# A change to a kernel

A Trainium2 kernel in Tile. Each change is traced through the code before it is run; then its result is given, and at the end why.

## The inputs

From the reference program:

~~~python
D_MODEL = 1024
BATCH = 1
SEQ = 512
DEPTH = 2
M_HEADS = 4
M_HEAD_DIM = 256
M_WIDTH = M_HEADS * M_HEAD_DIM
M_CHUNK = 128
CONV_WIDTH = 5
ATT_SLOTS = 8
ATT_HEAD_DIM = 64
ATT_PATTERNS = ((128, 1), (512, 4), (2048, 16))
N_PATTERNS = 3
ATT_HEADS = ATT_SLOTS * N_PATTERNS
ATT_WIDTH = ATT_HEADS * ATT_HEAD_DIM
ATT_OUT = ATT_SLOTS * ATT_HEAD_DIM
D_FF = -(-8 * D_MODEL // (3 * 256)) * 256
DN_ALPHA = (2 * DEPTH) ** 0.25
DN_BETA = (8 * DEPTH) ** -0.25
LN_EPS = 1e-5
NEG = -1e30
IN_SECTIONS = (2 * M_WIDTH, M_WIDTH, M_WIDTH, 4 * M_HEADS, 3 * ATT_WIDTH, 2 * D_MODEL)
N_IN = sum(IN_SECTIONS)
HEAD_DIM = 64
EPS = 1e-6
LRU_WIDTH = D_MODEL // 2
LRU_BLOCKS = 8
LRU_BLOCK = LRU_WIDTH // LRU_BLOCKS
LRU_CONV = 4
LRU_C = 8.0
SB_HEADS = 8
SB_WIDTH = SB_HEADS * HEAD_DIM
Q_BLOCK = 128
N_EVEN_SPLITS = 5
SWA_HEADS = D_MODEL // HEAD_DIM
SWA_KV_HEADS = 4
SWA_GROUP = SWA_HEADS // SWA_KV_HEADS
WINDOW = 128
D_FF_2 = 2816
FFN_CONV = 3
N_EVEN = (DEPTH + 1) // 2
def setup_inputs(seed=0):
    out = dict(first_inputs(seed))
    for name, value in second_inputs(seed + 1).items():
        if name != "x":
            out[name + "_2"] = value
    return out
def setup_inputs(seed=0):
    import zlib
    import numpy as np
    out = dict(_drawn_inputs(seed))
    spreads = {}
    factors = {'conv_w': 5.983,
     'conv_b': 64.0,
     'gn_w': 8.0,
     'b_ada': 5.513,
     'norm_mix_g_2': 8.0,
     'norm_ffn_g_2': 7.621,
     'ev_conv_b_2': 4.595,
     'ev_ba_2': 8.0,
     'ev_bx_2': 8.0,
     'ev_qn_g_2': 8.0,
     'ev_kn_g_2': 21.799,
     'od_qn_g_2': 24.319,
     'od_kn_g_2': 28.196,
     'od_sinks_2': 64.0,
     'ffn_conv_b_2': 8.0}
    for name, (base, spread) in spreads.items():
        noise = np.random.default_rng([zlib.crc32(name.encode()), seed]).standard_normal(out[name].shape)
        drawn = base * np.exp(spread * noise) if base else spread * noise
        out[name] = __import__('jax').numpy.asarray(drawn.astype(out[name].dtype))
    for name, factor in factors.items():
        out[name] = (out[name] * factor).astype(out[name].dtype)
    return out
~~~

## The kernel

This version passes the check below. Parts that the changes do not touch are left out, as marked.

~~~python
# ... lines 1 to 6 stand in the diff
from concourse import mybir
F32 = mybir.dt.float32
F32R = mybir.dt.float32r
AF = mybir.ActivationFunctionType
ALU = mybir.AluOpType
PSUM = bass.MemoryType.PSUM
P = 128
T = 512
D = 1024
KD = D // P
FF = 2816
KF = FF // P
DEPTH = 2
ALPHA = (2 * DEPTH) ** 0.25
LN_EPS = 1e-5
RMS_EPS = 1e-6
NBLK = 4176
CHUNK = 16
NCHUNK = NBLK // CHUNK
# ... lines 26 to 30 left out
HALVES = (slice(0, 256), slice(256, 512))
BIG = 1e30
QK0, V0, O0, GT0, AT0, BR0 = 0, 2048, 3072, 4096, 4112, 8720
def vec_layout():
    cols, at = {}, 0
    def put(name, n):
        nonlocal at
        cols[name] = at
        at += n
# ... lines 40 to 64 left out
VCOL, NVEC = vec_layout()
def vec_array(i):
    out = np.zeros((P, NVEC), np.float32)
    def put(name, v):
        v = np.asarray(v).reshape(-1, P).T
        out[:, VCOL[name]:VCOL[name] + v.shape[1]] = v
# ... lines 71 to 80 left out
        for sec, at in ((0, 0), (2, 32), (1, 64), (3, 96)):
# ... lines 82 to 102 left out
CST = {"sum": 0, "mean": 128, "ones": 256, "ident": 288, "bones": 416, "mf": 544, "mb": 672, "swa": 800, "strict": 1056}
# ... lines 104 to 108 left out
    def put(name, v, n=128, at=0):
        c[:, CST[name] + at:CST[name] + at + n] = v
# ... lines 111 to 176 left out
HP = (slice(0, 64), slice(64, 128))
class Mean:
    def __init__(self, m, pool, tag):
        self.m = m
        self.rows = pool.tile([P, T], F32, name=tag)
        self.last = {}
    def half(self, k, ap, hs):
        m, g = self.m, k % 4
        mm = m.nc.tensor.matmul(self.rows[32 * g:32 * g + 32, hs], m.cst("ones", 32), ap[:, hs], start=k < 4, stop=k >= 4,
                                tile_position=(0, 32 * g))
# ... lines 187 to 195 stand in the diff
class Total:
    def __init__(self, m):
        self.m = m
        self.acc = m.get()
        self.first = self.last = None
    def add(self, k, ap, hs):
        eng = self.m.nc.vector
        if k == 0:
            self.first = ap
        elif k < KD - 1:
            a = self.acc.f[:, hs]
            eng.tensor_tensor(out=a, in0=self.first[:, hs] if k == 1 else a, in1=ap[:, hs], op=ALU.add)
        else:
            self.last = ap
    def spread(self, tmp, hs):
        m, nc = self.m, self.m.nc
        b = m.pst.tile([P, T], F32, name="t")
        nc.tensor.matmul(b[:, hs], m.cst("mean"), self.acc.f[:, hs], start=True, stop=False)
        nc.tensor.matmul(b[:, hs], m.cst("mean"), self.last[:, hs], start=False, stop=True)
        return b
class Norm:
    def __init__(self, m, r, kind, cols, res=None):
        self.m, self.r, self.kind, self.cols, self.res = m, r, kind, cols, res
        self.sum = None
        self.tmp = None
        self.hold = {}
        self.tails = NTAIL
    def start(self, total):
        if self.sum is None:
            self.sum = Total(self.m) if total else Mean(self.m, self.m.pso, "o")
            self.tmp, self.y, self.a = self.m.get(), self.m.get(), self.m.get()
            if total:
                self.hold["acc"] = self.sum.acc
    def term(self, k, hs, bias=0.0):
        m = self.m
        if self.kind == "ln":
            return self.r[k].f
        if k not in self.hold:
            self.hold[k] = m.get()
        sq = self.hold[k].f
        m.nc.scalar.activation(sq[:, hs], self.r[k].f[:, hs], AF.Square, bias=bias)
        return sq
# ... lines 238 to 243 left out
    def whole(self, k):
        self.start(True)
        self.sum.add(k, self.term(k, slice(0, T)), slice(0, T))
# ... lines 247 to 250 left out
        if k == KD - self.tails - 1:
            self.m.load_rsqrt(self.r[k].f[:, 0:1])
    def tail(self, k, hs):
        self.sum.add(k, self.term(k, hs), hs)
    def half(self, k, hs, bias=0.0):
        self.start(False)
        self.sum.half(k, self.term(k, hs, bias), hs)
        self.free(k)
    LEAD = {"ln": (11, 4), "rms": (5, 0)}
# ... lines 260 to 276 stand in the diff
            return
# ... lines 278 to 289 stand in the diff
    def out(self, k, hs):
        m, nc = self.m, self.m.nc
        sc, sh = self.cols[0][:, k:k + 1], self.cols[1][:, k:k + 1]
        us = m.get()
        t, h = us.f[:, hs], self.u[k].h
        nc.vector.scalar_tensor_tensor(out=t, in0=self.r[k].f[:, hs], scalar=sc, in1=self.y.f[:, hs], op0=ALU.mult, op1=ALU.mult)
        nc.scalar.activation(h.r[:, hs], t, AF.Identity, bias=sh, scale=1.0)
        nc.vector.scalar_tensor_tensor(out=self.u[k].l.r[:, hs], in0=t, scalar=sh, in1=h.f[:, hs],
                                       op0=ALU.add, op1=ALU.subtract)
        m.put(us)
    def residual(self, k):
        m, nc = self.m, self.m.nc
# ... lines 302 to 319 stand in the diff
class Chain:
    def __init__(self, m, r, last):
        self.m, self.r = m, r
        self.ln = Norm(m, r, "ln", None, (m.vec("ln2_g1", 0, 8), m.vec("ln2_b1", 0, 8)))
        self.rms = last["n"] = m.rms_norm(0, 0, r)
        self.out = self.rms.out
    def lead(self):
        return self.ln.lead()
    def set_tails(self, n):
        return self.ln.set_tails(n)
    def whole(self, k):
        self.ln.whole(k)
    def tail(self, k, hs):
        self.ln.tail(k, hs)
    def mean(self, hs):
        self.ln.mean(hs)
    def squares(self, hs, n):
        self.ln.squares(hs, n)
    def scale(self, hs):
        nc, (g, b) = self.m.nc, self.ln.res
        self.ln.scale(hs)
        for k in range(KD):
            t = self.r[k].f[:, hs]
            nc.vector.scalar_tensor_tensor(out=t, in0=t, scalar=g[:, k:k + 1], in1=self.ln.y.f[:, hs], op0=ALU.mult, op1=ALU.mult)
            self.rms.half(k, hs, b[:, k:k + 1])
            nc.scalar.activation(t, t, AF.Identity, bias=b[:, k:k + 1], scale=1.0)
        self.rms.scale(hs)
# ... lines 347 to 349 left out
    def done(self):
        self.ln.done()
        self.rms.done()
class Model:
    def __init__(self, ctx, tc, ins, out, dbg=None, stop=None):
        self.tc, self.nc, self.ins, self.out, self.dbg_out, self.stop = tc, tc.nc, ins, out, dbg, stop
        self.plan = []
        pool = lambda name, bufs, **kw: ctx.enter_context(tc.tile_pool(name=name, bufs=bufs, **kw))
        self.cp = pool("cp", 1)
        self.wtp = pool("wtp", 2)
        self.whp = pool("whp", 5)
        self.adp = pool("adp", 2)
        self.drp = pool("drp", 2, space=bass.MemoryType.DRAM)
        self.sm = pool("sm", 4)
        self.pacc = pool("pacc", 3, space=PSUM)
        self.pss = pool("pss", 2, space=PSUM)
        self.pst = pool("pst", 1, space=PSUM)
        self.pso = pool("pso", 2, space=PSUM)
        self.slots = pool("slots", 1)
        self.freeq = deque(range(NSLOT))
        self.peak = NSLOT
        self.late = []
        self.flip = 0
# ... lines 373 to 378 stand in the diff
        return Slot(i, self.slots.tile([P, T], F32R if rounded else F32, name=f"slot{i}", tag=f"slot{i}"), rounded)
    def put(self, *slots):
        for s in slots:
            if isinstance(s, HL):
                self.freeq.append(s.h.i)
                self.freeq.append(s.l.i)
            elif isinstance(s, (list, tuple)):
                self.put(*s)
            else:
                self.freeq.append(s.i)
    def hl(self):
        return HL(self.get(True), self.get(True))
    def small(self, n, tag, bufs=None):
        return self.sm.tile([P, n], F32, name=tag, tag=tag, **({} if bufs is None else {"bufs": bufs}))
    def dbg(self, name, aps):
        if self.dbg_out is not None and name in self.dbg_out:
            for k, ap in enumerate(aps):
# ... lines 396 to 415 stand in the diff
    def proj(self, name, l, c, xs, k0=0):
        nc = self.nc
        if (name, l, c) in self.ready:
            return self.ready.pop((name, l, c))
        acc = self.pacc.tile([P, T], F32, name="acc")
        n = len(xs)
        for k in range(n):
            wh, wl = self.block(name, l, k0 + k, c)
            nc.tensor.matmul(acc, wh, xs[k].h.r, start=k == 0, stop=False)
            nc.tensor.matmul(acc, wh, xs[k].l.r, start=False, stop=False)
            nc.tensor.matmul(acc, wl, xs[k].h.r, start=False, stop=k == n - 1)
        return acc
    def proj_tokens(self, name, l, c, xs):
        nc = self.nc
        ws = []
        for k in range(len(xs)):
            n = len(self.plan) % UNIT * P
            self.block(name, l, k, c)
            self.block(name, l, k, c + P)
            ws.append((self.wh[:, n:n + 2 * P], self.wl[:, n:n + 2 * P]))
        accs = []
        for a in range(2):
            accs.append(self.pacc.tile([P, T], F32, name="acc"))
            last = None
            for b in range(2):
                acc, jj = accs[a][:, 256 * b:256 * b + 256], slice((2 * a + b) * P, (2 * a + b + 1) * P)
                for k, (wh, wl) in enumerate(ws):
                    m = nc.tensor.matmul(acc, xs[k].h.r[:, jj], wh, start=k == 0, stop=False)
                    if k == 0:
                        self.behind(m, last)
# ... lines 446 to 452 stand in the diff
                for a in range(len(specs))]
# ... lines 454 to 460 stand in the diff
                if (a, k) not in blks:
                    blks[a, k] = self.block(*specs[a][:2], k0 + k, specs[a][2])
                (wh, wl), acc = blks[a, k], accs[a]
                m = nc.tensor.matmul(acc[:, hs], wh, xs[k].h.r[:, hs], start=k == 0, stop=False)
                if k == 0:
                    self.behind(m, last[a])
                nc.tensor.matmul(acc[:, hs], wh, xs[k].l.r[:, hs], start=False, stop=False)
                last[a] = nc.tensor.matmul(acc[:, hs], wl, xs[k].h.r[:, hs], start=False, stop=k == n - 1)
                yield hs, a, k == n - 1, acc
    def fetch(self, specs):
        self.fetched = [(sp, [self.block(*sp[:2], k, sp[2]) for k in range(KD)]) for sp in specs]
    def begin(self, xs):
        accs = [self.pacc.tile([P, T], F32, name="acc") if a < 3 else self.pso.tile([P, T], F32, name="o")
                for a in range(len(self.fetched))]
        for k in range(KD):
            for acc, (sp, blks) in zip(accs, self.fetched):
                wh, wl = blks[k]
                self.nc.tensor.matmul(acc, wh, xs[k].h.r, start=k == 0, stop=False)
                self.nc.tensor.matmul(acc, wh, xs[k].l.r, start=False, stop=False)
                self.nc.tensor.matmul(acc, wl, xs[k].h.r, start=False, stop=k == KD - 1)
                self.ready[sp] = acc
    def behind(self, later, earlier):
        if earlier is not None:
# ... lines 484 to 489 stand in the diff
        return copy
    def vec(self, name, k=0, n=1):
        a = VCOL[name] + k
        return self.vecs[:, a:a + n]
    def cst(self, name, n=128):
        a = CST[name]
        return self.sums[:, a:a + n] if a < CST["ident"] else self.consts[:, a - CST["ident"]:a - CST["ident"] + n]
    def evac(self, out, in_):
        self.flip ^= 1
        if self.flip:
            self.nc.scalar.copy(out, in_)
        else:
# ... lines 502 to 517 stand in the diff
        nc.gpsimd.memset(self.eps[:, 1:2], RMS_EPS)
        zero = self.cp.tile([P, 1], F32, name="zero")
        nc.gpsimd.memset(zero, 0.0)
        self.zero = zero.to_broadcast([P, T])
# ... lines 522 to 537 stand in the diff
                nc.vector.tensor_scalar(out=v, in0=v, scalar1=0.5, scalar2=None, op0=ALU.mult)
        for name in ("eba", "ebx"):
            v = self.vec(name, 0, 4)
            nc.vector.tensor_scalar(out=v, in0=v, scalar1=0.5, scalar2=None, op0=ALU.mult)
        for name in ("eqg", "okg"):
            v = self.vec(name)
# ... lines 544 to 549 stand in the diff
        for blk in range(2):
            for l in range(DEPTH):
                self.adac[blk, l] = self.cp.tile([P, 48], F32, name=f"ada{blk}{l}")
        self.vn = [self.cp.tile([P, 4, 258], F32R, name=f"vn{k}") for k in range(2)]
        for k in range(2):
            col = self.small(4, "vcol")
# ... lines 556 to 561 stand in the diff
        bias = f"b_ada{l}" if blk == 0 else f"ada_b{l}"
        ad = self.adac[blk, l]
        for g in groups:
            accs = []
            for n in range(4):
                acc = self.get()
                for q in range(4):
                    wt = self.adp.tile([P, 2, T], F32, name="wada")
                    nc.sync.dma_start(out=wt, in_=w[4 * g + n, q])
                    for j in range(2):
                        k = 2 * q + j
                        c = self.csil[:, 8 * blk + k:8 * blk + k + 1]
                        if k == 0:
                            nc.vector.tensor_scalar(out=acc.f, in0=wt[:, j, :], scalar1=c, scalar2=None, op0=ALU.mult)
                        else:
                            nc.vector.scalar_tensor_tensor(out=acc.f, in0=wt[:, j, :], scalar=c, in1=acc.f,
                                                           op0=ALU.mult, op1=ALU.add)
                accs.append(acc)
                if n < 3:
                    yield
            rows = self.pss.tile([P, T], F32, name="s")
            for n, acc in enumerate(accs):
                nc.tensor.matmul(rows[32 * n:32 * n + 32, :], self.cst("ones", 32), acc.f, start=True, stop=True,
                                 tile_position=(0, 32 * n))
            self.put(accs)
            rs = self.get()
            yield
            nc.scalar.copy(rs.f, rows)
            cols = self.pst.tile([P, T], F32, name="t")
            for c in range(4):
                nc.tensor.transpose(cols[:, c * P:(c + 1) * P], rs.f[:, c * P:(c + 1) * P], self.ident)
            c0 = 16 * g
            nc.vector.tensor_tensor(out=ad[:, c0:c0 + 16].rearrange("p (n c) -> p n c", n=4),
                                    in0=cols.rearrange("p (c n e) -> p n c e", c=4, n=4)[:, :, :, 0],
                                    in1=self.vec(bias, c0, 16).rearrange("p (n c) -> p n c", n=4), op=ALU.add)
            sc = ad[:, 8:16] if g == 0 else ad[:, 32:40]
            if g != 1:
                nc.vector.tensor_scalar(out=sc, in0=sc, scalar1=1.0, scalar2=None, op0=ALU.add)
            if blk == 0 and g != 0:
                gt = ad[:, 16:24] if g == 1 else ad[:, 40:48]
# ... lines 602 to 613 stand in the diff
                nc.tensor.matmul(rows[32 * g:32 * g + 32, 0:256], self.csil[:, k:k + 1].to_broadcast([P, 32]),
                                 wt.f[:, 256 * j:256 * j + 256], start=k < 4, stop=k >= 4, tile_position=(0, 32 * g))
# ... lines 616 to 621 stand in the diff
        by = lambda ap: ap.rearrange("p (n f) -> p f n", n=2)[:, f]
        nc.vector.tensor_tensor(out=by(self.adac[0, 0][:, 0:16]), in0=t[:, 0:2], in1=by(self.vec("b_ada0", 0, 16)), op=ALU.add)
        self.put(rs)
    def background(self, n=1):
        for _ in range(n):
            while self.jobs:
                try:
                    next(self.jobs[0])
                    break
                except StopIteration:
                    self.jobs.popleft()
# ... lines 633 to 635 left out
    def rstd(self, var, eps, y, a, hs, with_ln=False):
        nc = self.nc
        col = self.eps[:, 0:1] if eps == LN_EPS else self.eps[:, 1:2]
        y, a, var = y.f[:, hs], a.f[:, hs], var[:, hs]
        if with_ln:
            self.behind(nc.scalar.activation(a, var, AF.Ln, bias=col, scale=1.0), self.table)
            nc.scalar.activation(y, a, AF.Exp, scale=-0.5)
        else:
            self.last_rsqrt = nc.scalar.activation(y, var, AF.Abs_reciprocal_sqrt, bias=col, scale=1.0)
# ... lines 645 to 647 left out
    def load_rsqrt(self, dep):
        t = self.small(1, "arsd")
        return self.nc.scalar.activation(t, dep, AF.Abs_reciprocal_sqrt, bias=1.0, scale=0.0)
    def conv(self, acc, out, taps, bias):
        nc = self.nc
        centre = [w for d, w in taps if d == 0][0]
        nc.scalar.activation(out, acc, AF.Identity, bias=bias, scale=centre)
# ... lines 655 to 660 left out
    def mlstm_gates(self, l, u):
        nc = self.nc
        acc = self.proj("w_in", l, "gates", u)
        bg = self.vec(f"bg{l}")
        it, ft, tmp, b = self.get(), self.get(), self.get(), self.get()
# ... lines 666 to 669 left out
        nc.scalar.activation(tmp.f[h64], tmp.f[h64], AF.Exp, scale=-1.0)
        nc.scalar.activation(tmp.f[h64], tmp.f[h64], AF.Ln, bias=1.0)
# ... lines 672 to 690 left out
        for src, dst in ((c, ccol), (m, ecol)):
# ... lines 692 to 700 left out
    def mlstm_head(self, l, hd, u, gates):
        nc = self.nc
        dr, ccol, ecol = gates
        rows = [self.get(), self.get()]
# ... lines 705 to 707 left out
        for m in (2 * hd, 2 * hd + 1, 8 + 2 * hd, 8 + 2 * hd + 1):
            acc = self.proj("w_in", l, QK0 + m * P, u)
            y, th = self.get(), self.get()
# ... lines 711 to 720 left out
        for a, acc in enumerate(self.proj_tokens("w_in", l, V0 + 2 * hd * P, u)):
# ... lines 722 to 734 left out
        for j in range(4):
# ... lines 736 to 742 left out
            for d in range(2):
                plain, diag = nb[d]
# ... lines 745 to 787 left out
        rs = self.small(4, "rs")
        nc.gpsimd.tensor_tensor(out=rs, in0=ve, in1=self.mhalf, op=ALU.pow)
        og = []
        for n in range(2):
            acc = self.proj("w_in", l, O0 + (2 * hd + n) * P, u)
            th = self.get()
# ... lines 794 to 803 left out
        res = []
# ... lines 805 to 815 left out
    def attention_pair(self, l, sp, u):
# ... lines 817 to 820 left out
        acc = self.proj("w_in", l, base, u)
        q0 = [self.query(acc, x, 0.125) for x in range(2)]
        acc = self.proj("w_in", l, base + 1536, u)
        k0 = [self.keys(acc, x, False) for x in range(2)]
        acc = self.proj("w_in", l, base + 3072, u)
# ... lines 826 to 847 left out
        for x in range(2):
            c1 = AT0 + 512 + sp * P + 64 * x
# ... lines 850 to 857 left out
            src = acc.rearrange("p (i b a) -> p a b i", a=4, b=4)
# ... lines 859 to 876 left out
        cols = lambda ap, x, i: ap.rearrange("p (x y i) -> p x y i", x=2, y=2)[:, x, :, i]
# ... lines 878 to 947 left out
        nc.tensor.transpose(t[0:16, 0:P], ls, self.ident)
# ... lines 949 to 953 left out
        for y, dst in enumerate((l0, w)):
# ... lines 955 to 959 left out
        nc.vector.tensor_tensor(out=nt(d.f), in0=nr(w.f), in1=nt(l0.f), op=ALU.subtract)
        nc.scalar.activation(d.f, d.f, AF.Tanh, scale=0.5)
        nc.gpsimd.tensor_tensor(out=w.f, in0=o12s.f, in1=o0s.f, op=ALU.subtract)
        nc.vector.scalar_tensor_tensor(out=w.f, in0=d.f, scalar=1.0, in1=w.f, op0=ALU.add, op1=ALU.mult)
        nc.vector.scalar_tensor_tensor(out=o0s.f, in0=w.f, scalar=0.5, in1=o0s.f, op0=ALU.mult, op1=ALU.add)
        self.put(l0, w, d, o12s)
        return o0s
# ... lines 967 to 972 stand in the diff
            self.residuals(3)
        self.dbg(f"hm{l}", [s.f for s in hm])
        ob = [self.attention_pair(l, sp, u) for sp in range(4)]
        self.dbg(f"ob{l}", [s.f for s in ob])
        hmp = []
        for s in hm:
            pr = self.hl()
            self.split(s.f, pr)
            self.put(s)
            hmp.append(pr)
        ya = []
        for m in range(8):
            if m >= 2:
                self.background()
            acc = self.proj("w_in", l, BR0 + m * P, u)
            th = self.get()
            nc.scalar.activation(th.f, acc, AF.Tanh, scale=0.5)
            acc = self.proj("w_a", l, m * P, hmp)
            nc.vector.scalar_tensor_tensor(out=th.f, in0=th.f, scalar=1.0, in1=acc, op0=ALU.add, op1=ALU.mult)
            ya.append(th)
# ... lines 993 to 1000 left out
        for m in range(8):
            self.background()
            acc = self.proj("w_in", l, BR0 + D + m * P, u)
            th = self.get()
# ... lines 1005 to 1015 left out
    def add_proj(self, name, l, xs, g, r, k0=0, norm=None, following=()):
# ... lines 1017 to 1032 left out
        def go(products, count):
            for _ in range(count):
                hs, a, done, acc = next(products)
# ... lines 1036 to 1040 left out
        def sums(products, hs):
            c0, c1 = norm.lead()
# ... lines 1043 to 1048 left out
        first, second = HALVES
# ... lines 1050 to 1059 left out
        ahead = self.proj_halves(following, norm.u, by_input=True)
# ... lines 1061 to 1068 left out
        self.later = self.later[n:]
    def ffn_first(self, l, u, g, r, norm, following):
        nc = self.nc
        for half in range(2):
            gs = []
            for f in range(11 * half, 11 * half + 11):
# ... lines 1075 to 1078 left out
                th, s = self.get(), self.get()
                nc.scalar.activation(th.f, a1, AF.Tanh, scale=0.5)
                nc.vector.scalar_tensor_tensor(out=s.f, in0=th.f, scalar=1.0, in1=a1, op0=ALU.add, op1=ALU.mult)
                nc.vector.tensor_tensor(out=s.f, in0=s.f, in1=a3, op=ALU.mult)
                pr = self.hl()
                self.split(s.f, pr)
                self.put(th, s)
                gs.append(pr)
                if f >= 3:
                    self.residuals(1)
            if half:
                self.put(u)
                self.finish_jobs()
            self.add_proj("w2", l, gs, g, r, 11 * half, norm=norm() if half else None, following=following)
    def first_block(self):
# ... lines 1094 to 1122 stand in the diff
            cols, res = self.ln_cols(f"{which}_g{l}", f"{which}_b{l}", sc, sh, ALPHA)
            last["n"] = Norm(self, r, "ln", cols, res)
            return last["n"]
        for l in range(DEPTH):
            u = norm.u
            self.dbg(f"u{l}", [s.h.f for s in u])
            mg = self.mixer(l, u)
            norm = ln_norm(l, "ln1", A(l, 4), A(l, 3))
            self.add_proj("w_out", l, mg, A(l, 2), r, norm=norm, following=[
                ("w1", l, 0), ("w3", l, 0), ("w1", l, P), ("w3", l, P), ("w1", l, 2 * P)])
            self.dbg(f"r{l}", [s.f for s in r])
            self.jobs.append(self.ada(*((0, 1) if l == 0 else (1, 0)), range(3)))
            if l == 0:
                self.ffn_first(l, norm.u, A(l, 5), r, lambda: ln_norm(0, "ln2", A(1, 1), A(1, 0)),
                               [("w_in", 1, c) for c in ("gates", QK0, QK0 + P)])
                norm = last["n"]
            else:
# ... lines 1140 to 1145 stand in the diff
        C = lambda k: cc[:, 8 * k:8 * k + 8]
        g, b = self.vec(g, 0, 8), self.vec(b, 0, 8)
        nc.vector.tensor_tensor(out=C(0), in0=g, in1=sc1, op=ALU.mult)
        nc.vector.tensor_tensor(out=C(1), in0=b, in1=sc1, op=ALU.mult)
        nc.vector.tensor_tensor(out=C(1), in0=C(1), in1=sh, op=ALU.add)
# ... lines 1151 to 1153 left out
    def rms_norm(self, l, which, x):
        ad = self.adac[1, l]
        cc = self.small(8, "cols2", 2)
        self.nc.vector.tensor_tensor(out=cc, in0=ad[:, 8 + 24 * which:16 + 24 * which],
                                     in1=self.vec(("nmix", "nffn")[which] + str(l), 0, 8), op=ALU.mult)
        return Norm(self, x, "rms", (cc, ad[:, 24 * which:24 * which + 8]))
    def head_norm(self, acc, gain):
        nc = self.nc
        raw, sq, y = self.get(), self.get(), self.get()
        nc.scalar.copy(raw.f, acc)
        nc.scalar.activation(sq.f, acc, AF.Square)
        var = self.pss.tile([P, T], F32, name="s")
        nc.tensor.matmul(var, self.cst("bones"), sq.f, start=True, stop=True)
        self.rstd(var, RMS_EPS, y, sq, slice(0, T), with_ln=True)
# ... lines 1168 to 1176 left out
    def queries(self, acc, gain):
        nc, sq = self.nc, self.get()
        nc.scalar.activation(sq.f, acc, AF.Square)
        var = self.pst.tile([P, T], F32, name="t")
# ... lines 1181 to 1185 left out
        self.rstd(var, RMS_EPS, SmallF(rq), SmallF(t), slice(0, 8), with_ln=True)
        self.put(sq)
        return qa, rq
    def keys(self, src, x, pool=True):
# ... lines 1190 to 1211 left out
        for acc in self.proj_tokens(name, l, c, u):
# ... lines 1213 to 1215 left out
    def lru(self, m, y, n2sp):
        nc = self.nc
        ths = []
        for n, (w, b) in enumerate((("wa", "eba"), ("wx", "ebx"))):
            bd = self.get()
            nc.scalar.dma_start(out=bd.f[:, 0:P], in_=self.ins[w][m])
            z = self.pss.tile([P, T], F32, name="s")
            nc.tensor.matmul(z, bd.f[:, 0:P], y.f, start=True, stop=True)
            th = self.get()
            nc.scalar.activation(th.f, z, AF.Tanh, bias=self.vec(b, m), scale=0.5)
            self.put(bd)
            ths.append(th)
        tau, b = ths
        c, c2 = n2sp[:, m:m + 1], self.n4sp[:, m:m + 1]
        a, w = self.get(), self.get()
        nc.scalar.activation(a.f, tau.f, AF.Exp, bias=c2, scale=c2)
        nc.scalar.activation(tau.f, tau.f, AF.Tanh, bias=c, scale=c)
        nc.vector.scalar_tensor_tensor(out=w.f, in0=a.f, scalar=1.0, in1=tau.f, op0=ALU.add, op1=ALU.mult)
        nc.vector.scalar_tensor_tensor(out=w.f, in0=a.f, scalar=-1.0, in1=w.f, op0=ALU.add, op1=ALU.subtract)
# ... lines 1235 to 1237 left out
        self.put(w)
        return a, tau, b
    def softplus_cols(self):
        nc = self.nc
# ... lines 1242 to 1248 stand in the diff
        nc.vector.tensor_tensor(out=y2, in0=y, in1=y, op=ALU.mult)
        n = 10
        nc.vector.tensor_scalar(out=s, in0=y2, scalar1=1.0 / (2 * n + 1), scalar2=1.0 / (2 * n - 1),
                                op0=ALU.mult, op1=ALU.add)
        for k in range(n - 2, -1, -1):
            nc.vector.tensor_tensor(out=s, in0=s, in1=y2, op=ALU.mult)
            nc.vector.tensor_scalar(out=s, in0=s, scalar1=1.0 / (2 * k + 1), scalar2=None, op0=ALU.add)
        nc.vector.tensor_tensor(out=s, in0=s, in1=y, op=ALU.mult)
        nc.vector.tensor_scalar(out=t, in0=lam, scalar1=2.0, scalar2=0.0, op0=ALU.mult, op1=ALU.min)
        nc.vector.scalar_tensor_tensor(out=s, in0=s, scalar=-4.0, in1=t, op0=ALU.mult, op1=ALU.add)
        return s
    def ln_exp_table(self, after):
        self.table = self.nc.scalar.preload_act_table_set("natural_log_exp_and_others")
        self.behind(self.table, after)
    def stick_weights(self, qa, ka, rq, i):
        nc = self.nc
        n = (i + 1) * P
        ii = slice(i * P, n)
        zp = self.pss.tile([P, T], F32, name="s")
# ... lines 1268 to 1270 left out
        nc.tensor.matmul(zp[:, w - 256:w], self.ident_r, self.strict.r[:, a:a + 256], start=False, stop=True)
        zs, es, ss = self.get(), self.get(), self.get()
        z, e, sp = (v.f[:, 0:n] for v in (zs, es, ss))
        nc.scalar.activation(z, zp[:, 0:n], AF.Copy, scale=rq)
        nc.scalar.activation(e, zp[:, 0:n], AF.Abs, scale=rq)
        nc.scalar.activation(e, e, AF.Exp, scale=-1.0)
        nc.scalar.activation(e, e, AF.Ln, bias=1.0)
# ... lines 1278 to 1299 left out
    def mix_even(self, u):
        nc = self.nc
        W = lambda c: self.proj("ev_w_in_2", 0, c, u)
# ... lines 1303 to 1318 left out
        for m in range(4):
            a, om, ix, g = lr[m]
            sq = nc.scalar.activation(om.f, om.f, AF.Sqrt, scale=-0.25)
# ... lines 1322 to 1335 left out
        def heads(pr):
            qa = self.queries(W(1024 + pr * P), self.vec("eqg"))
            ks = self.head_norm(W(1536 + pr * P), self.vec("ekg"))
# ... lines 1339 to 1363 left out
    def swa_weights(self, qa, k, rq, nsinks, i):
# ... lines 1365 to 1367 left out
        by = lambda ap: ap.rearrange("p (x w) -> p x w", x=2)
# ... lines 1369 to 1371 left out
        sc = self.small(2, "swa_sc", 4)
# ... lines 1373 to 1396 left out
    def mix_odd(self, u):
        nc = self.nc
        W = lambda c: self.proj("od_w_in_2", 0, c, u)
        self.ln_exp_table(self.last_rsqrt)
        ks = []
# ... lines 1402 to 1434 left out
    def ffn_second(self, l, u, g, r, norm):
        nc = self.nc
        for half in range(2):
            gs = []
            for f in range(11 * half, 11 * half + 11):
# ... lines 1440 to 1442 left out
                y, th = self.get(), self.get()
# ... lines 1444 to 1457 left out
    def second_block(self, x, norm):
        nc = self.nc
        last = {}
# ... lines 1461 to 1463 left out
        for l in range(DEPTH):
# ... lines 1465 to 1467 left out
            norm = self.rms_norm(l, 1, x)
# ... lines 1469 to 1474 left out
            norm = last["n"]
# ... lines 1476 to 1485 left out
_SHAPES = {
# ... lines 1487 to 1509 left out
def kernel(**inputs):
# ... lines 1511 to 1513 left out
    ins = {n: nc.dram_tensor(f"in_{n}_dram", s, F32, kind="ExternalInput").ap() for n, s in _SHAPES.items()}
# ... lines 1515 to 1522 left out
~~~

## The check

Each version is built for the chip and then run in the instruction-level simulator with its race detector on. The run must end, and the outputs must be finite and agree with the reference within bounds. A version can fail by a data race, a semaphore race, a deadlock, NaN or inf, wrong values, a read of memory that it has not written, or a refusal by the build. The simulator fills memory that was never written with NaN and refuses most reads of bytes that still belong to an earlier tile. Tile gives a tile its slot at its first write; tiles of one tag take their slots in the order in which the code first writes them, while other ready work may be reordered; a deadlock over slots is found when the kernel is built.

## Change 1, to the kernel above

~~~diff
--- before.py
+++ after.py
@@ -1,6 +1,6 @@
 import math
 from collections import deque
-from contextlib import ExitStack
+from contextlib import ExitStack, contextmanager
 import numpy as np
 import concourse.bass as bass
 import concourse.tile as tile
@@ -187,9 +187,12 @@
         if k < 4:
             m.behind(mm, self.last.get(g))
         self.last[g] = mm
-    def spread(self, tmp, hs):
+    def collect(self, tmp, hs):
+        self.m.nc.scalar.copy(tmp.f[:, hs], self.rows[:, hs])
+    def spread(self, tmp, hs, collected=False):
         m, nc = self.m, self.m.nc
-        nc.scalar.copy(tmp.f[:, hs], self.rows[:, hs])
+        if not collected:
+            self.collect(tmp, hs)
         b = m.pst.tile([P, T], F32, name="t")
         nc.tensor.matmul(b[:, hs], m.cst("sum"), tmp.f[:, hs], start=True, stop=True)
         return b
@@ -260,17 +263,22 @@
     def lead(self):
         return self.LEAD[self.kind]
     def mean(self, hs):
-        m, nc, r = self.m, self.m.nc, self.r
-        if self.kind != "ln":
-            return
+        if self.kind == "ln":
+            self.means(hs, self.sum.spread(self.tmp, hs))
+            self.centre(hs, range(KD))
+    def means(self, hs, mu):
+        m = self.m
         if hs.start == 0:
             self.sq = Mean(m, m.pss, "s")
-        mu = self.sum.spread(self.tmp, hs)
-        nc.scalar.copy(self.y.f[:, hs], mu[:, hs])
-        for k in range(KD):
+        m.nc.scalar.copy(self.y.f[:, hs], mu[:, hs])
+        self.sqs = {}
+    def centre(self, hs, ks):
+        m, nc, r = self.m, self.m.nc, self.r
+        for k in ks:
             nc.vector.tensor_tensor(out=r[k].f[:, hs], in0=r[k].f[:, hs], in1=self.y.f[:, hs], op=ALU.subtract)
-        self.sqs = [m.get() for _ in range(KD)]
-        for k in range(KD):
+        for k in ks:
+            self.sqs[k] = m.get()
+        for k in ks:
             nc.scalar.activation(self.sqs[k].f[:, hs], r[k].f[:, hs], AF.Square)
     def squares(self, hs, n):
         if self.kind != "ln":
@@ -278,12 +286,12 @@
         for k in range(4 * n, 4 * n + 4):
             self.sq.half(k, self.sqs[k].f, hs)
             self.m.put(self.sqs[k])
-    def scale(self, hs):
+    def scale(self, hs, collected=False):
         m = self.m
         if hs.start == 0:
             self.u = [m.hl() for _ in range(KD)] if self.cols is not None else []
         if self.kind == "ln":
-            var, eps = self.sq.spread(self.a, hs), LN_EPS
+            var, eps = self.sq.spread(self.a, hs, collected), LN_EPS
         else:
             var, eps = self.sum.spread(self.tmp, hs), RMS_EPS
         m.rstd(var, eps, self.y, self.a, hs)
@@ -302,18 +310,9 @@
         (g, b), r = self.res, self.r[k].f
         nc.vector.scalar_tensor_tensor(out=r, in0=r, scalar=g[:, k:k + 1], in1=self.y.f, op0=ALU.mult, op1=ALU.mult)
         nc.scalar.activation(r, r, AF.Identity, bias=b[:, k:k + 1], scale=1.0)
-    def plain(self, hs):
-        self.mean(hs)
-        self.squares(hs, 0)
-        self.squares(hs, 1)
-        self.scale(hs)
-        for k in range(KD):
-            eng = self.m.nc.gpsimd if k in (2, 5, 7) else self.m.nc.vector
-            eng.tensor_tensor(out=self.r[k].f[:, hs], in0=self.r[k].f[:, hs], in1=self.y.f[:, hs], op=ALU.mult)
-        self.done()
     def done(self):
         m = self.m
-        if self.kind == "ln" and self.cols is not None:
+        if self.res is not None and self.cols is not None:
             m.later += [lambda k=k: self.residual(k) for k in range(KD)]
         m.put(self.tmp, self.a, list(self.hold.values()), m.late)
         m.late = [self.y]
@@ -373,6 +372,7 @@
         self.ready = {}
         self.jobs = deque()
         self.later = []
+        self.wt_next = None
     def get(self, rounded=False):
         i = self.freeq.popleft()
         self.peak = min(self.peak, len(self.freeq))
@@ -396,20 +396,22 @@
                 self.nc.sync.dma_start(out=self.dbg_out[name][k], in_=ap)
         if self.stop == name:
             raise StopIteration
+    def chunk(self, n):
+        self.wt_next = self.wtp.tile([P, CHUNK * P], F32, name="wt")
+        self.nc.sync.dma_start(out=self.wt_next, in_=self.ins["ws"][n].rearrange("p a b -> p (a b)"))
     def block(self, name, l, k, c):
         nc = self.nc
         n = len(self.plan)
         self.plan.append((name, l, k, c))
         if n % CHUNK == 0:
-            self.wt = self.wtp.tile([P, CHUNK * P], F32, name="wt")
-            nc.sync.dma_start(out=self.wt, in_=self.ins["ws"][n // CHUNK].rearrange("p a b -> p (a b)"))
+            if self.wt_next is None:
+                self.chunk(n // CHUNK)
+            self.wt, self.wt_next = self.wt_next, None
         if n % UNIT == 0:
             self.wh = self.whp.tile([P, UNIT * P], F32R, name="wh")
             self.wl = self.whp.tile([P, UNIT * P], F32R, name="wl")
             src = self.wt[:, (n % CHUNK) * P:(n % CHUNK + UNIT) * P]
-            copy = nc.scalar.copy(self.wh, src)
-            if n == 0:
-                self.behind(copy, self.last_rsqrt)
+            nc.scalar.copy(self.wh, src)
             nc.vector.tensor_tensor(out=self.wl, in0=src, in1=self.wh, op=ALU.subtract)
         s = slice((n % UNIT) * P, (n % UNIT + 1) * P)
         return self.wh[:, s], self.wl[:, s]
@@ -446,7 +448,7 @@
                     nc.tensor.matmul(acc, xs[k].l.r[:, jj], wh, start=False, stop=False)
                     last = nc.tensor.matmul(acc, xs[k].h.r[:, jj], wl, start=False, stop=k == len(xs) - 1)
         return accs
-    def proj_halves(self, specs, xs, k0=0, by_input=False):
+    def proj_halves(self, specs, xs, k0=0, by_input=False, blks=None):
         nc = self.nc
         n = len(xs)
         accs = [self.pacc.tile([P, T], F32, name="acc") if a < 3 else self.pso.tile([P, T], F32, name="o")
@@ -454,7 +456,7 @@
         order = [(a, k) for a in range(len(specs)) for k in range(n)]
         if by_input:
             order.sort(key=lambda ak: ak[1])
-        blks = {}
+        blks = {} if blks is None else blks
         last = [None] * len(specs)
         for hs in HALVES:
             for a, k in order:
@@ -484,6 +486,18 @@
             self.tc.add_manual_dep(later.ins, earlier.ins.name,
                                    mybir.DependencyInfo(mybir.DependencyClass.NoSync, mybir.DependencyReason.DATA),
                                    reason="accumulation groups of one bank")
+    @contextmanager
+    def in_order(self):
+        traced = self.nc.cur_bb.bb.instructions
+        n = len(traced)
+        yield
+        last = {}
+        for i in list(traced[n:]):
+            if i.engine in (mybir.EngineType.PE, mybir.EngineType.DVE, mybir.EngineType.Activation):
+                if i.engine in last:
+                    self.tc.add_manual_dep(i, last[i.engine].name, mybir.DependencyInfo(
+                        mybir.DependencyClass.NoSync, mybir.DependencyReason.DATA), reason="order of the text")
+                last[i.engine] = i
     def split(self, src, pair):
         copy = self.nc.scalar.copy(pair.h.r, src)
         self.nc.vector.tensor_tensor(out=pair.l.r, in0=src, in1=pair.h.f, op=ALU.subtract)
@@ -502,16 +516,21 @@
             self.nc.vector.tensor_copy(out, in_)
     def setup(self):
         nc = self.nc
-        self.vecs = self.cp.tile([P, NVEC], F32, name="vecs")
-        nc.sync.dma_start(out=self.vecs, in_=self.ins["vecs"])
+        cols = self.cp.tile([P, 16], F32, name="c_cols")
+        nc.sync.dma_start(out=cols, in_=self.ins["vecs"][:, VCOL["c1"]:VCOL["c1"] + 16])
         n = CST["ident"]
         self.sums = self.cp.tile([P, n], F32, name="sums")
         nc.scalar.dma_start(out=self.sums, in_=self.ins["cst"][:, 0:n])
         self.x = [self.get() for _ in range(KD)]
-        for k in range(KD):
-            (nc.sync if k % 2 else nc.scalar).dma_start(out=self.x[k].f, in_=self.ins["xT"][k])
+        for hs in HALVES:
+            for k in range(KD):
+                (nc.sync if k % 2 or hs.start else nc.scalar).dma_start(out=self.x[k].f[:, hs], in_=self.ins["xT"][k][:, hs])
+            if hs.start == 0:
+                self.vecs = self.cp.tile([P, NVEC], F32, name="vecs")
+                nc.sync.dma_start(out=self.vecs, in_=self.ins["vecs"])
+                self.chunk(0)
+                self.adas = deque([self.ada_load(0)])
         self.consts = self.cp.tile([P, NCST - n], F32, name="consts")
-        nc.scalar.dma_start(out=self.consts, in_=self.ins["cst"][:, n:])
         self.ident = self.cst("ident")
         self.eps = self.cp.tile([P, 2], F32, name="eps")
         nc.gpsimd.memset(self.eps[:, 0:1], LN_EPS)
@@ -522,16 +541,15 @@
         self.mhalf = self.cp.tile([P, 4], F32, name="mhalf")
         nc.gpsimd.memset(self.mhalf, -0.5)
         self.ident_r = self.cp.tile([P, 128], F32R, name="ident_r")
-        nc.vector.tensor_copy(self.ident_r, self.ident)
         self.csil = self.cp.tile([P, 16], F32, name="csil")
-        c = self.vec("c1", 0, 16)
+        self.n4sp = self.cp.tile([P, 4], F32, name="n4sp")
         th = self.small(16, "th_c")
-        nc.scalar.activation(th, c, AF.Tanh, scale=0.5)
+        nc.scalar.activation(th, cols, AF.Tanh, scale=0.5)
         nc.vector.tensor_scalar(out=th, in0=th, scalar1=0.5, scalar2=0.5, op0=ALU.mult, op1=ALU.add)
-        nc.vector.tensor_mul(self.csil, th, c)
-        self.n2sp = self.softplus_cols()
-        self.n4sp = self.cp.tile([P, 4], F32, name="n4sp")
-        nc.vector.tensor_scalar(out=self.n4sp, in0=self.n2sp, scalar1=2.0, scalar2=None, op0=ALU.mult)
+        nc.vector.tensor_mul(self.csil, th, cols)
+        self.setup_tiles()
+    def setup_columns(self):
+        nc = self.nc
         for l in range(DEPTH):
             for name, n in ((f"conv_w{l}_0", 96), (f"gn_w{l}", 8), (f"fcw{l}_0", 4 * KF)):
                 v = self.vec(name, 0, n)
@@ -544,6 +562,8 @@
             nc.vector.tensor_scalar(out=v, in0=v, scalar1=0.125, scalar2=None, op0=ALU.mult)
         v = self.vec("b_ada0", 8, 8)
         nc.vector.tensor_scalar(out=v, in0=v, scalar1=1.0, scalar2=None, op0=ALU.add)
+    def setup_tiles(self):
+        nc = self.nc
         self.dup = self.cp.tile([P, 1], F32, name="dup")
         nc.gpsimd.memset(self.dup, 1.0 / 32)
         self.adac = {}
@@ -556,6 +576,10 @@
             nc.gpsimd.memset(col, (1 - k) / 16.0)
             for j in (256, 257):
                 nc.vector.tensor_copy(self.vn[k][:, :, j], col)
+    def setup_late(self):
+        nc = self.nc
+        nc.sync.dma_start(out=self.consts, in_=self.ins["cst"][:, CST["ident"]:])
+        nc.vector.tensor_copy(self.ident_r, self.ident)
     def ada(self, blk, l, groups):
         nc = self.nc
         w = self.ins["ada1" if blk == 0 else "ada2"][l]
@@ -602,12 +626,15 @@
                 nc.vector.tensor_scalar(out=gt, in0=gt, scalar1=0.5, scalar2=None, op0=ALU.mult)
             self.put(rs)
             yield
-    def ada_tile(self, f):
+    def ada_load(self, f):
+        ws = [self.get() for _ in range(4)]
+        for q, wt in enumerate(ws):
+            self.nc.sync.dma_start(out=wt.f, in_=self.ins["ada0"][f, q])
+        return ws
+    def ada_sums(self):
         nc = self.nc
         rows = self.pss.tile([P, T], F32, name="s")
-        for q in range(4):
-            wt = self.get()
-            nc.sync.dma_start(out=wt.f, in_=self.ins["ada0"][f, q])
+        for q, wt in enumerate(self.adas.popleft()):
             for j in range(2):
                 k = 2 * q + j
                 g = k % 4
@@ -616,6 +643,9 @@
             self.put(wt)
         rs = self.get()
         nc.scalar.copy(rs.f[:, 0:256], rows[:, 0:256])
+        return rs
+    def ada_columns(self, f, rs):
+        nc = self.nc
         t = self.pst.tile([P, T], F32, name="t")
         for j in range(2):
             nc.tensor.matmul(t[:, j:j + 1], rs.f[:, P * j:P * j + P], self.dup, start=True, stop=True)
@@ -967,6 +997,9 @@
     def mixer(self, l, u):
         nc = self.nc
         gates = self.mlstm_gates(l, u)
+        if l == 0:
+            self.n2sp = self.softplus_cols()
+            nc.vector.tensor_scalar(out=self.n4sp, in0=self.n2sp, scalar1=2.0, scalar2=None, op0=ALU.mult)
         hm = []
         for hd in range(4):
             hm += self.mlstm_head(l, hd, u, gates)
@@ -1094,29 +1127,9 @@
         nc = self.nc
         r = self.x
         A = lambda l, k: self.adac[0, l][:, 8 * k:8 * k + 8]
-        norm = Norm(self, r, "ln", None)
-        for k in range(KD):
-            norm.half(k, slice(0, T))
-        self.behind(self.load_rsqrt(r[5].f[:, 0:1]), self.sp_exp)
-        norm.plain(slice(0, T))
-        specs = [("w_in", 0, c) for c in ("gates", 0, P, 8 * P, 9 * P)]
-        accs = [(self.pacc if n < 3 else self.pso).tile([P, T], F32, name="acc" if n < 3 else "o") for n in range(5)]
-        norm.u = [self.hl() for _ in range(KD)]
-        for k in range(KD):
-            self.ada_tile(k)
-            sc, sh = A(0, 1)[:, k:k + 1], A(0, 0)[:, k:k + 1]
-            u, t = norm.u[k], self.get()
-            nc.scalar.activation(u.h.r, r[k].f, AF.Identity, bias=sh, scale=sc)
-            nc.vector.tensor_scalar(out=t.f, in0=r[k].f, scalar1=sc, scalar2=sh, op0=ALU.mult, op1=ALU.add)
-            nc.vector.tensor_tensor(out=u.l.r, in0=t.f, in1=u.h.f, op=ALU.subtract)
-            self.put(t)
-            nc.gpsimd.tensor_scalar(out=r[k].f, in0=r[k].f, scalar1=ALPHA, scalar2=0.0, op0=ALU.mult, op1=ALU.add)
-            for sp, acc in zip(specs, accs):
-                wh, wl = self.block(*sp[:2], k, sp[2])
-                nc.tensor.matmul(acc, wh, u.h.r, start=k == 0, stop=False)
-                nc.tensor.matmul(acc, wh, u.l.r, start=False, stop=False)
-                nc.tensor.matmul(acc, wl, u.h.r, start=False, stop=k == KD - 1)
-        self.ready.update(zip(specs, accs))
+        with self.in_order():
+            norm = self.first_norm(r, A(0, 1), A(0, 0))
+        self.setup_late()
         self.jobs.append(self.ada(0, 0, [1, 2]))
         last = {}
         def ln_norm(l, which, sc, sh):
@@ -1140,6 +1153,69 @@
                 self.ffn_first(l, norm.u, A(l, 5), r, lambda: Chain(self, r, last),
                                [("ev_w_in_2", 0, m * P) for m in range(4)])
         return r, last["n"]
+    def first_norm(self, r, sc, sh):
+        nc = self.nc
+        first, second = HALVES
+        specs = [("w_in", 0, c) for c in ("gates", 0, P, 8 * P, 9 * P)]
+        blks = {}
+        def weights(k):
+            for a, sp in enumerate(specs):
+                if k < KD:
+                    blks[a, k] = self.block(*sp[:2], k, sp[2])
+        norm = Norm(self, r, "ln", (sc, sh))
+        self.load_rsqrt(self.eps[:, 0:1])
+        for k in range(KD):
+            norm.half(k, first)
+        self.setup_columns()
+        norm.mean(first)
+        weights(0)
+        norm.squares(first, 0)
+        norm.squares(first, 1)
+        norm.scale(first)
+        self.adas.append(self.ada_load(1))
+        self.ada_columns(0, self.ada_sums())
+        norm.out(0, first)
+        ahead = self.proj_halves(specs, norm.u, by_input=True, blks=blks)
+        def products():
+            for a, sp in enumerate(specs):
+                _, _, done, acc = next(ahead)
+                if done:
+                    self.ready[sp] = acc
+        def other(k):
+            if k == 1:
+                for j in range(KD):
+                    norm.half(j, second)
+                norm.sum.collect(norm.tmp, second)
+            elif k == 2:
+                norm.means(second, norm.sum.spread(norm.tmp, second, True))
+            elif k in (3, 4):
+                norm.centre(second, range(4 * k - 12, 4 * k - 8))
+            elif k == 5:
+                norm.squares(second, 0)
+                norm.squares(second, 1)
+                norm.sq.collect(norm.a, second)
+            elif k == 6:
+                norm.scale(second, True)
+        for k in range(KD):
+            if k + 2 < KD:
+                self.adas.append(self.ada_load(k + 2))
+            rs = self.ada_sums() if k + 1 < KD else None
+            weights(k + 1)
+            products()
+            if rs is not None:
+                self.ada_columns(k + 1, rs)
+                norm.out(k + 1, first)
+            other(k)
+        norm.out(0, second)
+        for k in range(KD):
+            if k + 1 < KD:
+                norm.out(k + 1, second)
+            products()
+        norm.done()
+        def residual(k):
+            nc.vector.scalar_tensor_tensor(out=r[k].f, in0=r[k].f, scalar=ALPHA, in1=norm.y.f, op0=ALU.mult, op1=ALU.mult)
+        self.later += [lambda k=k: residual(k) for k in range(KD)]
+        return norm
     def ln_cols(self, g, b, sc1, sh, alpha):
         nc = self.nc
         cc = self.small(32, "cols", 2)
@@ -1242,7 +1318,7 @@
         lam = self.vec("elam", 0, 4)
         t, e, y, y2, s = (self.cp.tile([P, 4], F32, name=f"sp{k}") for k in range(5))
         nc.scalar.activation(t, lam, AF.Abs)
-        self.sp_exp = nc.scalar.activation(e, t, AF.Exp, scale=-1.0)
+        nc.scalar.activation(e, t, AF.Exp, scale=-1.0)
         nc.vector.tensor_scalar(out=y, in0=e, scalar1=2.0, scalar2=None, op0=ALU.add)
         nc.vector.reciprocal(y, y)
         nc.vector.tensor_tensor(out=y, in0=y, in1=e, op=ALU.mult)
~~~

### Trace

1. The hunks in order.
 - `Mean.spread` is split: `collect` copies `rows` to SBUF, and `collected` skips that copy.
 - `Norm.mean` becomes `means` (makes `sq` in `pss` tag "s", copies mu to `y`) plus `centre` (subtract, square into slots); `sqs` becomes a dict.
 - `scale` takes `collected`; `plain` goes; `done` queues residuals only where `res` is set.
 - `chunk`/`wt_next` allow an early weight load; `block` loses the order behind `last_rsqrt`.
 - `proj_halves` accepts ready `blks`.
 - `in_order` chains every PE, DVE and ACT instruction traced in the block to the one before it on its engine.
 - `setup` is split: `cols` [128,16], x loaded by halves, `setup_columns`, `setup_tiles`, and `setup_late` (consts, `ident_r`).
 - `ada_tile` becomes `ada_load`, `ada_sums` ("s") and `ada_columns` ("t").
 - `mixer` forms `n2sp` and `n4sp` at l == 0.
 - `first_block` calls `first_norm` inside `in_order`; `softplus_cols` drops `sp_exp`.

2. Constants. Is anything from `consts` read before `setup_late`? Within `first_norm`, the matmul constants are `m.cst("ones", 32)` at 256 and `m.cst("sum")` at 0, both below `CST["ident"]` = 288, so both come from `sums`, loaded in `setup`. `ada_columns` uses `self.dup`, set in `setup_tiles`. The transposes with `ident` come later, in `ada` and the mixer, after `setup_late`. `csil` is computed from `cols`, columns c1 to c1+15, the same 16 values as before. Each read has its writer.

3. Vectors. `setup_columns` scales `b_ada0` columns 8 to 15 and is called before `self.ada_columns(0, ...)`, which reads them. `elam` is read in the mixer, after the `vecs` load. `n4sp` is allocated in `setup` and written in the mixer at l == 0, ahead of `lru` in the second block.

4. Weight blocks. `weights(0)` issues (0..4, 0) before the generator starts, and `weights(k + 1)` runs before `products()` of trip k. The generator at trip k looks up `blks[a, k]`, already present. The plan order is k-major, 40 blocks, as in the removed loop (for k, then for specs). `chunk(0)` presets `wt_next`; block 0 takes it and sets it to None; block 16 and block 32 call `chunk(1)` and `chunk(2)`. The second half reuses all 40 blocks; whether five "wh" buffers hold them depends on `UNIT`, which is left out.

5. Product count. `proj_halves` yields 40 times for the first half, then 40 for the second. The first loop calls `products()` 8 times with 5 `next` each, and the last loop does the same: 80 in all. The `norm.out(k, ...)` calls precede the products that read them: out(0, first) before trip 0, out(k+1) at the end of trip k, and out(0, second) before the last loop. `done` is true in the second half at k = 7, and `ready` is filled for all five specs. The counts agree.

6. Bank tag "s", two buffers. `sq` is first written in `squares(first, 0)` and last read by `norm.sq.collect(norm.a, second)` at k = 5. Each `ada_sums` uses one more "s", read by its ACT copy before the next is made. Two at most, so it fits. Tag "t", one buffer: each `spread` result and each `ada_columns` tile is consumed before the next is written in text order. `means` copies mu at k = 2 after that trip's `ada_columns(3, rs)`, so it fits too.

7. Bank tag "o", two buffers. `norm.half` calls `start(False)`, which makes `Mean(self.m, self.m.pso, "o")`: one tile `rows` [128, 512]. It is written by `norm.half(k, first)` in columns 0 to 255 and read by `norm.mean(first)`. The same tile is written again in columns 256 to 511 by `norm.half(j, second)` and read by `norm.sum.collect(norm.tmp, second)`, both in `other(1)`. Its release therefore depends on the copy in `other(1)`.
 `proj_halves` with five specs takes `pacc` for a = 0, 1, 2 and `self.pso.tile(..., name="o")` for a = 3 and a = 4. Pool `pso` has 2 buffers.

8. Is the fifth accumulator written before `rows` is released? Trip k = 0: `ada_load(2)`, `ada_sums()`, `weights(1)`, then `products()`. With `by_input=True` the order is sorted by k, so the five `next` calls issue a = 0, 1, 2, 3, 4 at k = 0 on the first half. a = 3 takes the second "o" buffer. a = 4's first matmul, `start=k == 0`, is that tile's first write and needs a third buffer. After `products()` come `ada_columns(1)`, `out(1, first)` and `other(0)`, which does nothing. Trip 1 repeats products (a = 0..4, k = 1) and only then does `other(1)` run the second-half sums. So at trip 0 the live "o" tiles are `rows`, acc 3 and acc 4: three over two buffers. Acc 3 and acc 4 are released only after readers in the mixer.

9. Could the scheduler let the second-half sums go ahead of acc 4's matmul? The whole of `first_norm` lies in `with self.in_order()`, which adds, for each PE instruction, a dependency on the previous PE one. The chain is: acc 4's first matmul, then the rest of trip 0, trip 1's products, then the matmuls of `norm.half(j, second)`. Acc 4's matmul waits for the slot of `rows`; that slot waits for `collect(second)`; the copy reads what the second-half matmuls write; those follow acc 4's matmul in the PE chain. That is a cycle independent of timing.

10. Could the removed version's layout have avoided this? There the Mean covered the whole width and `plain` finished with `rows` before the accumulators were first written, so two "o" accumulators fitted. The eight PSUM banks (3 + 2 + 1 + 2) are all taken, matching the eight 2 KiB banks the Trainium skill gives for PSUM, so no bank is spare either.

11. Other places. `norm.centre` in two parts fills `sqs` 0 to 7 before `squares` at k = 5. `norm.y` second-half columns hold the mean until `scale` at k = 6 rewrites them with the rstd, after the centring. The slot total depends on `NSLOT`, which is left out.

12. Weighing. Steps 2 to 6 show no wrong read or count. The "o" tag needs three tiles with two buffers while the ordering chain fixes the third's first write ahead of the release; that is certain on every schedule and is met when the kernel is built, before any value is computed. The forecast is a deadlock over slots.

Verdict before the run: it deadlocks (chance of passing: 5 in 100).

### Result

The version deadlocked.

~~~text
DeadlockException: Deadlock detected!
Tile o_301 (needed by I-314, InstMatmult from kernel.py::466) is waiting for a slot of tag 'o' (without tag= or offset=, a tile's tag is its name) of pool 'pso' (bufs=2); all of that tag's slots are held by o_160, o_300.
Tile slot48_539 (needed by I-543, InstDMACopy from kernel.py::632) is waiting for a slot of tag 'slot48' (without tag= or offset=, a tile's tag is its name) of pool 'slots' (bufs=1); all of that tag's slots are held by slot48_277.
Tile slot51_542 (needed by I-546, InstDMACopy from kernel.py::632) is waiting for a slot of tag 'slot51' (without tag= or offset=, a tile's tag is its name) of pool 'slots' (bufs=1); all of that tag's slots are held by slot51_325.
Tile wt_933 (needed by I-934, InstDMACopy from kernel.py::401) is waiting for a slot of tag 'wt' (without tag= or offset=, a tile's tag is its name) of pool 'wtp' (bufs=2); all of that tag's slots are held by wt_395, wt_558.
Tile wada_5656 (needed by I-5657, InstDMACopy from kernel.py::594) is waiting for a slot of tag 'wada' (without tag= or offset=, a tile's tag is its name) of pool 'adp' (bufs=2); all of that tag's slots are held by wada_5648, wada_5652.
If the tiles on a line above must be live at the same time, raise bufs= for their tag or give some of them another tag.
  line 1592, in kernel: with tile.TileContext(nc) as tc, ExitStack() as ctx:
~~~

## Trying a fix

Steps 8 and 9 find this fault: o_160 is `rows`, o_300 is acc 3, and o_301 is acc 4, whose first matmul is I-314. The repair places the second-half sums and their `collect` before trip 0's products, which releases `rows` while keeping all five accumulators.

~~~diff
--- before.py
+++ after.py
@@ -1176,4 +1176,7 @@
         self.ada_columns(0, self.ada_sums())
         norm.out(0, first)
+        for j in range(KD):
+            norm.half(j, second)
+        norm.sum.collect(norm.tmp, second)
         ahead = self.proj_halves(specs, norm.u, by_input=True, blks=blks)
         def products():
@@ -1183,9 +1186,5 @@
                     self.ready[sp] = acc
         def other(k):
-            if k == 1:
-                for j in range(KD):
-                    norm.half(j, second)
-                norm.sum.collect(norm.tmp, second)
-            elif k == 2:
+            if k == 2:
                 norm.means(second, norm.sum.spread(norm.tmp, second, True))
             elif k in (3, 4):
~~~

In the PE chain the second-half sums now precede acc 4's first matmul, so `rows` is released by a copy that needs no product. Tag "o" then holds two accumulators, "s" at most two tiles and "t" one. The column range copied to `tmp` is unchanged until trip 2. The plan order and slot calls stay as they were. Left-out `UNIT`, which must let five "wh" buffers hold 40 blocks, and a hidden second fault are the remaining risks. Chance of passing: 80 in 100.

The patched version passed the check.

The run confirms that placing the second-half sums and their `collect` before trip 0's products removes the deadlock; the patched version was not run on a chip. It cures the fault: every accumulator stays, and `rows` is released without waiting for a product. What it gives up is the place of those sums behind the products of trips 0 and 1: in the PE order the first product now follows the second-half sums, and so also the load of the second half of x. Acc 4's first matmul also waits for the copy in `collect`.

## Why change 1 failed

Tile holds a tile's slot until its last access, and that rule decides the case together with the PE order that `in_order` adds in the code. Before the change, `plain` finished with the full-width sums before the first product, so their slot was free for the second accumulator in `pso`, and no halves were interleaved with products.

On a chip. The build stops while the instructions are being ordered, so no program exists and nothing reaches a chip.

The trace in hindsight. Steps 7 to 9 decided it, and they hold: three live "o" tiles over two buffers, and a PE chain that fixes the order of the waits.

One detail is false: step 3 says that `setup_columns` scales `b_ada0` columns 8 to 15, but the code adds 1.0 to them (`scalar1=1.0`, `op0=ALU.add`); the order of write and read that the step checks is right.

Step 4 left open whether five "wh" buffers suffice, and step 11 left the slot total open, since `UNIT` and `NSLOT` are unprinted; the patched version, with those lines unchanged, settles both for the check. Step 8's mixer release of accumulators 3 and 4 rested partly on left-out lines.

To carry over. When a change keeps a tile live across interleaved work and also fixes an engine's instruction order, count the live tiles of each tag at every first write, and check that the release of a needed slot does not depend, through that fixed order and the data dependencies, on the instruction waiting for it.
